# A change to a kernel

A Trainium2 kernel in raw Bass. Each change is traced through the code before it is run; then its result is given, and at the end why.

## The inputs

From the reference program:

~~~python
D_MODEL = 1024
BATCH = 1
SEQ = 512
DEPTH = 2
H_ATTN = 8
D_ATTN = 64
ATTN_QK = H_ATTN * 2 * D_ATTN
ATTN_V = H_ATTN * 2 * D_ATTN
Q_BLOCK = 128
N_BUCKETS = 32
MAX_DISTANCE = 128
H_MLSTM = 4
DK_MLSTM = 128
DV_MLSTM = 256
MLSTM_QK = H_MLSTM * DK_MLSTM
MLSTM_V = H_MLSTM * DV_MLSTM
N_MLSTM_GATES = 4
CONV_WIDTH = 3
MLSTM_CHUNK = 64
D_FF = ((8 * D_MODEL // 3 + 255) // 256) * 256
EPS = 1e-6
SPLIT_SIZES = (ATTN_QK, ATTN_QK, ATTN_V, MLSTM_QK, MLSTM_QK, MLSTM_V, MLSTM_V,
               N_MLSTM_GATES * H_MLSTM, D_MODEL, D_MODEL)
D_IN = 2 * ATTN_QK + ATTN_V + 2 * MLSTM_QK + 2 * MLSTM_V + N_MLSTM_GATES * H_MLSTM + 2 * D_MODEL
kernel_name = 'hybrid_diffattn_mlstm_encoder'
_drawn_inputs = setup_inputs
def setup_inputs(seed: int = 0) -> dict:
    key = jax.random.key(seed)
    ks = jax.random.split(key, 24)
    nrm = jax.random.normal
    D = D_MODEL
    def gain(k, n):
        return 1.0 + 0.05 * nrm(k, (DEPTH, n), jnp.float32)
    ib = 0.1 * nrm(ks[13], (DEPTH, 2, H_MLSTM), jnp.float32)
    fb = jnp.linspace(3.0, 6.0, H_MLSTM, dtype=jnp.float32) + 0.1 * nrm(ks[14], (DEPTH, 2, H_MLSTM), jnp.float32)
    return {
        'x': nrm(ks[0], (BATCH, SEQ, D), jnp.float32),
        'rel_bias': 0.5 * nrm(ks[1], (N_BUCKETS, H_ATTN), jnp.float32),
        'ln_mix_pre': gain(ks[2], D),
        'ln_mix_post': gain(ks[3], D),
        'ln_ffn_pre': gain(ks[4], D),
        'ln_ffn_post': gain(ks[5], D),
        'w_in': nrm(ks[6], (DEPTH, D, D_IN), jnp.float32) * D ** -0.5,
        'lambda_q1': 0.1 * nrm(ks[7], (DEPTH, D_ATTN), jnp.float32),
        'lambda_k1': 0.1 * nrm(ks[8], (DEPTH, D_ATTN), jnp.float32),
        'lambda_q2': 0.1 * nrm(ks[9], (DEPTH, D_ATTN), jnp.float32),
        'lambda_k2': 0.1 * nrm(ks[10], (DEPTH, D_ATTN), jnp.float32),
        'attn_subln': gain(ks[11], 2 * D_ATTN),
        'mlstm_conv': nrm(ks[12], (DEPTH, CONV_WIDTH, 2 * MLSTM_QK), jnp.float32) * CONV_WIDTH ** -0.5,
        'mlstm_gate_bias': jnp.concatenate([ib, fb], axis=1),
        'mlstm_norm': gain(ks[15], MLSTM_V),
        'w_branch_attn': nrm(ks[16], (DEPTH, ATTN_V, D), jnp.float32) * ATTN_V ** -0.5,
        'w_branch_mlstm': nrm(ks[17], (DEPTH, MLSTM_V, D), jnp.float32) * MLSTM_V ** -0.5,
        'w_out': nrm(ks[18], (DEPTH, D, D), jnp.float32) * D ** -0.5,
        'w_gate_up': nrm(ks[19], (DEPTH, D, 2 * D_FF), jnp.float32) * D ** -0.5,
        'w_down': nrm(ks[20], (DEPTH, D_FF, D), jnp.float32) * D_FF ** -0.5,
    }
def setup_inputs(seed=0):
    import zlib
    import numpy as np
    out = dict(_drawn_inputs(seed))
    spreads = {}
    factors = {'lambda_q2': 3.392}
    for name, (base, spread) in spreads.items():
        noise = np.random.default_rng([zlib.crc32(name.encode()), seed]).standard_normal(out[name].shape)
        drawn = base * np.exp(spread * noise) if base else spread * noise
        out[name] = __import__('jax').numpy.asarray(drawn.astype(out[name].dtype))
    for name, factor in factors.items():
        out[name] = (out[name] * factor).astype(out[name].dtype)
    return out
~~~

## The kernel

This version passes the check below. Parts that the changes do not touch are left out, as marked.

~~~python
import math
from contextlib import ExitStack, contextmanager
import concourse.bass as bass
from concourse import mybir
F32 = mybir.dt.float32
F32R = mybir.dt.float32r
ALU = mybir.AluOpType
ACT = mybir.ActivationFunctionType
P = 128
D = 1024
T = 512
KC = D // P
TB = T // P
HA = 8
DA = 64
HM = 4
DK = 128
DV = 256
DFF = 2816
FC = DFF // P
# ... lines 21 to 24 left out
U_GATE = 0
U_ATT = U_GATE + 2
U_MLSTM = U_ATT + 3 * HA
U_MERGE = U_MLSTM + 6 * HM
U_OUT = U_MERGE + 4 * KC
U_FFN = U_OUT + KC
U_DOWN = U_FFN + 2 * FC
UNITS = U_DOWN + 3 * KC
RAW_SLOTS = 4
SPLIT_SLOTS = 2
# ... lines 35 to 42 left out
TOEP_SIZE = (P + 1) * 2 * T
class Count:
    def __init__(self):
        self.base, self.k = 0, 0
    def next(self, n=1):
        self.k += n
        return self.base + self.k
    def now(self):
        return self.base + self.k
# ... lines 52 to 62 left out
def hybrid_encoder(nc, depth, x_in, stream, small_in, rel_in, onehot_in, rows_dram, toep_dram, out):
    ctx = ExitStack()
    with ctx:
        sem = lambda name: ctx.enter_context(nc.semaphore(name))
        free = [nc.sbuf_base + (-nc.sbuf_base) % 64]
        def place(name, shape, dt, at=None):
            n = 4
            for s in shape[1:]:
                n *= s
            n += -n % 64
            off = free[0] if at is None else at
            if at is None:
                free[0] += n
            return nc.alloc_sbuf_tensor_at(name, shape, dt, offset=off), off + n
        def new(name, shape, dt=F32):
            return place(name, shape, dt)[0]
        ident = new("ident", [P, P])
        ones = new("ones", [P, T])
# ... lines 81 to 83 left out
        mask_fw = new("mask_fw", [P, P])
        mask_bw = new("mask_bw", [P, P])
        small_all = new("small_all", [P, depth, SMALL])
        small = new("small", [P, SMALL])
        lam = new("lam", [P, 8])
        raw = [new(f"raw{i}", [P, D]) for i in range(RAW_SLOTS)]
        w_hi = [new(f"w_hi{i}", [P, D], F32R) for i in range(SPLIT_SLOTS)]
        w_lo = [new(f"w_lo{i}", [P, D], F32R) for i in range(SPLIT_SLOTS)]
        x = new("x", [P, KC, T])
        h_at = free[0]
        h_hi = new("h_hi", [P, KC, T], F32R)
        h_lo = new("h_lo", [P, KC, T], F32R)
        y, _ = place("y", [P, KC, T], F32, h_at)
# ... lines 97 to 102 stand in the diff
        m_at = free[0]
        m_hi = new("m_hi", [P, KC, T], F32R)
# ... lines 105 to 109 left out
        s_tile = [new(f"s{i}", [P, T]) for i in range(8)]
        q_t = [new(f"q_t{i}", [P, T]) for i in range(2)]
# ... lines 112 to 118 stand in the diff
        for i in range(2):
            t_, at = place(f"v_tok{i}", [P, TB, P], F32, at)
            v_tok.append(t_)
        for i in range(TB):
            t_, at = place(f"a_t{i}", [P, T], F32, at)
            a_t.append(t_)
        for i in range(2):
            t_, at = place(f"bias{i}", [P, TOEP], F32, at)
            bias.append(t_)
        at = work_at
        gates = []
# ... lines 130 to 133 left out
        at = work_at
# ... lines 135 to 138 left out
        masked, masked_at = [], at
# ... lines 140 to 142 left out
        qm, at = place("qm", [P, T], F32, at)
        km, at = place("km", [P, T], F32, at)
# ... lines 145 to 148 left out
        vm, at = place("vm", [P, TB, DV + 1], F32, at)
# ... lines 150 to 153 left out
        hm, at = place("hm", [P, TB, DV], F32, at)
        hp, at = place("hp", [P, 8], F32, at)
        hg, at = place("hg", [P, 2, 2, TB], F32, at)
        sel, at = place("sel", [P, 2, P], F32, at)
        dn, at = place("dn", [P, 4, TB], F32, at)
        assert at <= nc.sbuf_usable_end, at
        free[0] = max(free[0], at)
        at = work_at
        g_hi, at = place("g_hi", [P, KC, T], F32R, at)
        g_lo, at = place("g_lo", [P, KC, T], F32R, at)
# ... lines 164 to 169 left out
        f_hi, at = place("f_hi", [P, FC, T], F32R, mix_at)
        f_lo, at = place("f_lo", [P, FC, T], F32R, at)
        sil = []
        for i in range(2):
            t_, at = place(f"sil{i}", [P, T], F32, at)
            sil.append(t_)
        pf, at = place("pf", [P, T], F32, at)
        assert at <= nc.sbuf_usable_end, at
        onehot, at = place("onehot", [N_BUCKETS, 2 * T], F32, work_at)
        relt, at = place("relt", [N_BUCKETS, HA], F32, at)
        rows, at = place("rows", [HA, 2 * T], F32, at)
        pj = [ctx.enter_context(nc.psum_tensor(f"pj{i}", [P, T], F32)) for i in range(2)]
        sc = [ctx.enter_context(nc.psum_tensor(f"sc{i}", [P, T], F32)) for i in range(2)]
        tp = [ctx.enter_context(nc.psum_tensor(f"tp{i}", [P, T], F32)) for i in range(2)]
        oa = ctx.enter_context(nc.psum_tensor("oa", [P, T], F32))
        mi = ctx.enter_context(nc.psum_tensor("mi", [P, T], F32))
        s_raw = [sem(f"raw_full{i}") for i in range(RAW_SLOTS)]
        s_hi = sem("w_hi_done")
        s_split = sem("w_split_done")
        s_unit = [sem(f"unit_done{i}") for i in range(2)]
        s_pj_free = [sem(f"pj_free{i}") for i in range(2)]
        s_sc_free = [sem(f"sc_free{i}") for i in range(2)]
        s_tp_free = [sem(f"tp_free{i}") for i in range(2)]
        s_oa_free = sem("oa_free")
        s_mi_free = sem("mi_free")
# ... lines 195 to 200 stand in the diff
        s_sq = sem("square_ready")
        s_squsd = sem("square_summed")
# ... lines 203 to 205 left out
        s_h = sem("h_chunk_ready")
        s_act = sem("act_chain")
# ... lines 208 to 220 left out
        s_vtr = sem("v_transposed")
        s_vtok = sem("v_tokens_ready")
        s_sc = sem("scores_done")
        s_max = sem("row_max_ready")
        s_exp = sem("exp_ready")
        s_a = sem("a_ready")
        s_atr = sem("a_transposed")
        s_at = sem("a_t_ready")
        s_pv = sem("pv_done")
        s_sqa = sem("head_square_ready")
        s_ssa = sem("head_square_summed")
        s_ra = sem("head_rinv_ready")
        s_ao = sem("head_output_ready")
        s_hpar = sem("mlstm_head_params_ready")
        s_bc = sem("stabiliser_broadcast")
        s_mask = sem("masked_ready")
        s_dexp = sem("decay_ready")
        s_cv = sem("conv_ready")
        s_qm = sem("silu_ready")
# ... lines 240 to 251 left out
        s_sg = sem("merge_sigmoid_ready")
        s_mg = sem("merged_ready")
# ... lines 254 to 259 stand in the diff
        block = ctx.enter_context(nc.Block())
        @block.sync
# ... lines 262 to 267 stand in the diff
                    sp.dma_start(raw[s][:], stream[bass.ds(i * RAW_SLOTS + s, 1), :, :].rearrange("a p n -> (a p) n")).then_inc(s_raw[s], 16)
        @block.gpsimd
        def _(pool):
            pool.memset(ident[:], 0.0).then_inc(s_pool, 1)
            pool.memset(mask_fw[:], 0.0).then_inc(s_pool, 1)
            pool.memset(mask_bw[:], 0.0).then_inc(s_pool, 1)
            pool.memset(ones[:], 1.0).then_inc(s_const, 1)
# ... lines 275 to 301 left out
        def _(pe):
            pj_use = [Count(), Count()]
            sc_use = [Count(), Count()]
            tp_use = [Count(), Count()]
            oa_use, mi_use = Count(), Count()
# ... lines 307 to 313 stand in the diff
            pe.wait_ge(s_in, 64)
            for i in range(2):
# ... lines 316 to 351 stand in the diff
            def taken(bank):
# ... lines 353 to 382 stand in the diff
                         oa_use: 2, mi_use: 2, hparn: 1, qmn: 1, vmtokn: 2, amn: 1, hnn: 1}
            per_layer = {pj_use[0]: 71, pj_use[1]: 71,
# ... lines 385 to 391 stand in the diff
                pe.wait_ge(s_lam_in, lamn.next())
# ... lines 393 to 401 stand in the diff
                    pe.wait_ge(s_ready, cnt.next())
# ... lines 403 to 429 stand in the diff
                        taken(e)
                        for j in range(TB):
                            mm = pe.transpose(tp[e][:, j * P:(j + 1) * P], vm_t[e][:, j * P:(j + 1) * P], ident[:])
                        mm.then_inc(s_vmtr, 1)
                    pe.wait_ge(s_qm, qmn.next())
                    for jb in range(TB):
                        pe.wait_ge(s_sc_free[jb % 2], sc_use[jb % 2].next())
# ... lines 437 to 453 left out
                    for e in range(2):
                        pe.wait_ge(s_sc_free[e], sc_use[e].next())
                        for tb in range(TB):
                            mm = pe.transpose(sc[e][:, tb * P:(tb + 1) * P], hm[:, tb, e * P:(e + 1) * P], ident[:])
                        mm.then_inc(s_htr, 1)
                mon.next(2 * HM)
                with loop(pe, KC, {pj_use[0]: 2, pj_use[1]: 2}) as i:
                    tile(l, U_MERGE, h_hi, h_lo, i * 4)
                    tile(l, U_MERGE + 1, h_hi, h_lo, i * 4)
                    pe.wait_ge(s_mo, mon.now())
                    tile(l, U_MERGE + 2, a_hi, a_lo, i * 4)
                    tile(l, U_MERGE + 3, m_hi, m_lo, i * 4)
# ... lines 466 to 478 stand in the diff
                pe.wait_ge(s_ff, ffn.next(FC))
                for j in range(KC):
                    pe.wait_ge(s_pj_free[j % 2], pj_use[j % 2].next())
# ... lines 482 to 490 stand in the diff
            def link(ins):
# ... lines 492 to 497 stand in the diff
            act.dma_start(relt[:], rel_in).then_inc(s_in, 16)
            act.dma_start(small_all[:], small_in.rearrange("l p c -> p l c")).then_inc(s_in, 16)
            act.wait_ge(s_const, 7)
            for i in range(2):
# ... lines 502 to 513 stand in the diff
                act.activation(sq[k % 2][:], src, ACT.Square).then_inc(s_sq, 1)
            def rinv_from_mi(width, ready):
                link(act.activation(rinv[:], mi[:], ACT.Ln, scale=1.0 / width, bias=eps[:]))
                act.sem_inc(s_mi_free, 1)
                act.activation(rinv[:], rinv[:], ACT.Exp, scale=-0.5).then_inc(ready, 1)
            def norm_before():
                for k in range(KC):
                    act.wait_ge(s_x, xn.next())
                    square(x[:, k, :], k)
                act.wait_ge(s_squsd, squsd.next(KC))
                rinv_from_mi(D, s_rinv)
                for k in range(KC):
                    act.wait_ge(s_hf, hfn.next())
                    act.activation(h_hi[:, k, :], hf[k % 3][:], ACT.Copy).then_inc(s_hhi, 1)
# ... lines 528 to 535 stand in the diff
                ins = act.activation(dst, pj[u % 2][:], func, scale=scale, bias=bias_ap)
                if done is None:
                    ins.then_inc(s_pj_free[u % 2], 1)
                else:
                    link(ins)
                    act.sem_inc(s_pj_free[u % 2], 1)
                    act.sem_inc(done, 1)
            def load_bias(h, passed, b):
                act.dma_start(bias[b][:], toep_dram[bass.ds(passed + h, 1), P - 1:P - 1 + P * 2 * T].rearrange(
                    "a (p n) -> (a p) n", p=P)[:, 0:TOEP]).then_inc(s_bias[b], 16)
            tpi = [0]
            def from_tp(dst, done, cnt, s_full):
# ... lines 548 to 552 left out
                act.sem_inc(done, 1)
            def qkv(l, h, extra):
                p = h % 2
                u = U_ATT + 3 * h
                evac(l, u, extra, q_t[p][:], scale=DA ** -0.5)
                evac(l, u + 1, extra, k_t[p][:])
                evac(l, u + 2, extra, v_t[:])
            def v_tokens(p):
# ... lines 561 to 567 stand in the diff
                act.wait_ge(s_lam_sum, lamn.next())
                link(act.activation(lam[:, 2:4], mi[:, 0:2], ACT.Exp))
                act.sem_inc(s_mi_free, 1)
                act.sem_inc(s_lam_exp, 1)
# ... lines 572 to 574 left out
                link(act.activation(g_abs[:], g_f[:], ACT.Abs))
                link(act.activation(g_abs[:], g_abs[:], ACT.Exp, scale=-1.0))
# ... lines 577 to 613 stand in the diff
                        act.wait_ge(s_mask, maskn.next())
                        for jb in range(TB):
# ... lines 616 to 619 left out
                            if rest.stop > rest.start:
                                act.activation(tile_[:, rest], tp[d][:, rest], ACT.Exp, bias=b)
                            last = act.activation(tile_[:, me], masked[d][:, jb, :], ACT.Exp, bias=b)
# ... lines 623 to 632 stand in the diff
                        act.wait_ge(s_vmtr, vmtrn.next())
                        link(act.activation(vm[:, :, e * P:(e + 1) * P],
                                            tp[e][:].rearrange("p (b n) -> p b n", b=TB), ACT.Copy))
                        act.sem_inc(s_tp_free[e], 1)
                        act.sem_inc(s_vmtok, 1)
                    evac(l, U_MLSTM + 4, h * 3, sig_o[0][:], func=ACT.Sigmoid)
                    for tb in range(TB):
                        act.wait_ge(s_hm, hmn.next())
                        last = act.activation(sq[tb // 2][:, tb % 2 * DV:(tb % 2 + 1) * DV], hm[:, tb, :], ACT.Square, accum_out=dn[:, 2, tb:tb + 1])
# ... lines 642 to 658 left out
            act.wait_ge(s_x, xn.next(KC))
# ... lines 660 to 662 left out
        def _(dve):
            chain = Count()
            def link(ins):
# ... lines 666 to 672 stand in the diff
                return t_[:, bass.ds(i, 1), :].rearrange("p a t -> p (a t)")
            def norm_before(g):
                dve.wait_ge(s_rinv, rinvn.next())
                def low(k):
                    dve.wait_ge(s_hhi, hhin.next())
                    dve.tensor_tensor(h_lo[:, k, :], hf[k % 3][:], h_hi[:, k, :].bitcast(F32),
                                      ALU.subtract).then_inc(s_h, 1)
# ... lines 680 to 688 left out
            def norm_after(l, last_units, g):
                for j, u in enumerate(last_units):
                    dve.wait_ge(s_unit[u % 2], unit(l, u))
# ... lines 692 to 707 stand in the diff
            with loop(dve, depth, per_layer) as l:
                link(dve.tensor_scalar(small[:], small_all[:, bass.ds(l, 1), :].rearrange("p a c -> p (a c)"),
                                       1.0, None, ALU.mult))
                dve.tensor_tensor(lam[:, 0:2], small[:, C_LQ1:C_LQ1 + 2], small[:, C_LK1:C_LK1 + 2],
                                  ALU.mult).then_inc(s_lam_in, 1)
# ... lines 713 to 728 left out
                dve.tensor_tensor(g_fm[:], cum_f[:], m_run[:], ALU.add).then_inc(s_gfm, 1)
                dve.tensor_scalar(neg_m[:], m_run[:], -1.0, None, ALU.mult).then_inc(s_grel, 1)
# ... lines 731 to 739 stand in the diff
                        dve.memset(junk[:], 0.0)
                        link(dve.tensor_tensor_reduce(out=s_tile[t][:], in0=sc[t % 2][:],
                                                      in1=bias[b][:, T - P - qb * P:2 * T - P - qb * P],
                                                      scale=1.0, scalar=-3e38, op0=ALU.add, op1=ALU.max,
                                                      accum_out=stat[:, 0, t:t + 1]))
# ... lines 745 to 772 stand in the diff
                        for d in range(2):
                            dve.tensor_scalar(hg[:, g, d, :], src[:, :, bass.ds(h + 32 * d, 1)].rearrange("p b a -> p (b a)"),
                                              1.0, None, ALU.mult)
                    dve.memset(vm[:, :, DV:DV + 1], 1.0)
                    for d in range(2):
# ... lines 778 to 787 stand in the diff
                        link(dve.tensor_scalar(cv[:], bank[:], hp[:, 3 * j + 1:3 * j + 2], None, ALU.mult))
                        link(dve.scalar_tensor_tensor(out=cv[:, 1:T], in0=bank[:, 0:T - 1], scalar=hp[:, 3 * j:3 * j + 1],
                                                      in1=cv[:, 1:T], op0=ALU.mult, op1=ALU.add))
                        link(dve.scalar_tensor_tensor(out=cv[:, 0:T - 1], in0=bank[:, 1:T],
                                                      scalar=hp[:, 3 * j + 2:3 * j + 3],
# ... lines 793 to 798 stand in the diff
                        for d in range(2):
                            r = slice(jb * P, T) if d == 0 else slice(0, (jb + 1) * P)
                            t_ = d_tile[4 * d + jb]
                            last = dve.scalar_tensor_tensor(out=t_[:, r], in0=sc[jb % 2][:, r], scalar=DK ** -0.5,
                                                            in1=t_[:, r], op0=ALU.mult, op1=ALU.mult)
                        if jb < TB - 1:
                            last.then_inc(s_sc_free[jb % 2], 1)
# ... lines 806 to 808 left out
                    for tb in range(TB):
                        dve.wait_ge(s_num, numn.next(2))
                        f, b_ = (oa, mi) if tb % 2 == 0 else (tp[0], tp[1])
                        for d, bank in enumerate((f, b_)):
                            last = dve.tensor_scalar(dn[:, d, tb:tb + 1], bank[:, DV:DV + 1], -1.0,
# ... lines 814 to 941 left out
    rows_dram = nc.dram_tensor("rows_scratch", (HA, 2 * T), F32, kind="Internal").ap()
    toep_dram = nc.dram_tensor("toeplitz_scratch", (HA, TOEP_SIZE), F32, kind="Internal").ap()
# ... lines 944 to 947 left out
~~~

## The check

Each version is built for the chip and then run in the instruction-level simulator with its race detector on. The run must end, and the outputs must be finite and agree with the reference within bounds. A version can fail by a data race, a semaphore race, a deadlock, NaN or inf, wrong values, a read of memory that it has not written, or a refusal by the build. The simulator fills memory that was never written with NaN and refuses most reads of bytes that still belong to an earlier tile.

## Change 1, to the kernel above

~~~diff
--- before.py
+++ after.py
@@ -97,6 +97,7 @@
         sq = [new(f"sq{i}", [P, T]) for i in range(2)]
         hf = [new(f"hf{i}", [P, T]) for i in range(3)]
         rinv = new("rinv", [P, T])
+        acc = hf[2]
         mix_at = free[0]
         a_hi = new("a_hi", [P, KC, T], F32R)
         a_lo = new("a_lo", [P, KC, T], F32R)
@@ -112,7 +113,7 @@
         k_t = [new(f"k_t{i}", [P, T]) for i in range(2)]
         v_t = new("v_t", [P, T])
         sqa = new("sqa", [P, T])
-        stat = new("stat", [P, 4, 8])
+        stat = new("stat", [P, 5, 8])
         junk = new("junk", [P, 1])
         at = m_at
         v_tok, a_t, bias = [], [], []
@@ -195,6 +196,7 @@
         s_const = sem("const_done")
         s_in = sem("inputs_in")
         s_rel = sem("rel_rows_done")
+        s_rows = sem("rows_copied")
         s_rowd = sem("rows_in_dram")
         s_toep = sem("toeplitz_in_dram")
         s_x = sem("x_chunk_ready")
@@ -254,6 +256,10 @@
         s_sil = sem("silu_gate_ready")
         s_ff = sem("ffn_chunk_ready")
         s_y = sem("y_ready")
+        s_sqy = sem("output_square_ready")
+        s_sqacc = sem("output_square_added")
+        s_acc = sem("output_squares_ready")
+        s_accsum = sem("output_squares_summed")
         s_out = sem("out_written")
         def unit(l, u, extra=0):
             return l * (UNITS // 2) + (u // 2 + 1) + extra
@@ -262,6 +268,12 @@
         def _(sp):
             for s in range(RAW_SLOTS):
                 sp.dma_start(raw[s][:], stream[s]).then_inc(s_raw[s], 16)
+            sp.wait_ge(s_rows, 1)
+            sp.dma_start(rows_dram, rows[:]).then_inc(s_rowd, 16)
+            sp.wait_ge(s_rowd, 16)
+            for h in range(HA):
+                skew = bass.AP(toep_dram.tensor, h * TOEP_SIZE, [[2 * T + 1, P], [1, 2 * T]])
+                sp.dma_start(skew, rows_dram[h:h + 1, :].to_broadcast([P, 2 * T])).then_inc(s_toep, 16)
             with sp.Fori(1, depth * UNITS // RAW_SLOTS) as i:
                 for s in range(RAW_SLOTS):
                     sp.wait_ge(s_split, i * RAW_SLOTS + (s + 1 - RAW_SLOTS))
@@ -307,7 +319,7 @@
             sqn, hn, vtokn, an, atn, sqan = (Count() for _ in range(6))
             lamn, greln, gemn = Count(), Count(), Count()
             hparn, qmn, vmtokn, amn, hnn = (Count() for _ in range(5))
-            mon, mgn, ffn = Count(), Count(), Count()
+            mon, mgn, ffn, accn = Count(), Count(), Count(), Count()
             for s in [*s_pj_free, *s_sc_free, *s_tp_free, s_oa_free, s_mi_free]:
                 pe.sem_inc(s, 1)
             pe.wait_ge(s_const, 7)
@@ -316,36 +328,49 @@
                 pe.wait_ge(s_sc_free[i], sc_use[i].next())
                 mm = pe.matmul(sc[i][0:HA, :], relt[:], onehot[:, i * T:(i + 1) * T], start=True, stop=True)
                 mm.then_inc(s_rel, 1)
-            def product(l, u, uoff, bank, hi, lo, blocks, k0=0, first=True, last=True, chunk_wait=None):
+            def block_product(bank, b, k, hi, lo, kk, first, last):
+                w = slice(k * P, (k + 1) * P)
+                pe.matmul(pj[bank][:], w_hi[b][:, w], hi[:, kk, :], start=first, stop=False)
+                pe.matmul(pj[bank][:], w_hi[b][:, w], lo[:, kk, :], start=False, stop=False)
+                return pe.matmul(pj[bank][:], w_lo[b][:, w], hi[:, kk, :], start=False, stop=last)
+            def product(l, u, uoff, bank, hi, lo, blocks, k0=0, first=True, last=True, at_chunk=None, chunk0=0):
                 b = u % 2
                 pe.wait_ge(s_split, l * UNITS + uoff + (u + 1))
                 for k in range(blocks):
-                    if chunk_wait is not None:
-                        pe.wait_ge(s_h, chunk_wait.next())
-                    w = slice(k * P, (k + 1) * P)
-                    pe.matmul(pj[bank][:], w_hi[b][:, w], hi[:, k0 + k, :], start=first and k == 0, stop=False)
-                    pe.matmul(pj[bank][:], w_hi[b][:, w], lo[:, k0 + k, :], start=False, stop=False)
-                    mm = pe.matmul(pj[bank][:], w_lo[b][:, w], hi[:, k0 + k, :], start=False,
-                                   stop=last and k == blocks - 1)
+                    for work in (at_chunk or {}).get(chunk0 + k, ()):
+                        work()
+                    mm = block_product(bank, b, k, hi, lo, k0 + k, first and k == 0, last and k == blocks - 1)
                 mm.then_inc(s_unit[b], 1)
-            def tile(l, u, hi, lo, uoff=0, chunk_wait=None):
+            def tile(l, u, hi, lo, uoff=0, at_chunk=None, chunk0=0):
                 pe.wait_ge(s_pj_free[u % 2], pj_use[u % 2].next())
-                product(l, u, uoff, u % 2, hi, lo, KC, chunk_wait=chunk_wait)
-            def sum_square(k, sqn):
+                product(l, u, uoff, u % 2, hi, lo, KC, at_chunk=at_chunk, chunk0=chunk0)
+            def tile_pair(l, u):
+                for d in range(2):
+                    pe.wait_ge(s_pj_free[d], pj_use[d].next())
+                    pe.wait_ge(s_split, l * UNITS + (u + d + 1))
+                for k in range(KC):
+                    pe.wait_ge(s_h, hn.next())
+                    for d in range(2):
+                        mm = block_product(d, d, k, h_hi, h_lo, k, k == 0, k == KC - 1)
+                        if k == KC - 1:
+                            mm.then_inc(s_unit[d], 1)
+            def sum_square(k):
                 if k == 0:
                     pe.wait_ge(s_mi_free, mi_use.next())
                 pe.wait_ge(s_sq, sqn.next())
                 pe.matmul(mi[:], ones[:, 0:P], sq[k % 2][:], start=k == 0, stop=k == KC - 1).then_inc(s_squsd, 1)
-            def proj(l, h, hoff=0):
+            def sum_output():
+                pe.wait_ge(s_acc, accn.next())
+                pe.wait_ge(s_mi_free, mi_use.next())
+                pe.matmul(mi[:], ones[:, 0:P], acc[:], start=True, stop=True).then_inc(s_accsum, 1)
+            def proj(l, h, hoff=0, at_chunk=None):
                 for j in range(3):
-                    tile(l, U_ATT + 3 * h + j, h_hi, h_lo, 3 * hoff)
+                    tile(l, U_ATT + 3 * h + j, h_hi, h_lo, 3 * hoff, at_chunk, j * KC)
             tpi = [0]
-            def transpose4(srcs, done, ready, ready_sem):
+            def transpose4(srcs, done):
                 b = tpi[0] % 2
                 tpi[0] += 1
                 pe.wait_ge(s_tp_free[b], tp_use[b].next())
-                if ready_sem is not None:
-                    pe.wait_ge(ready_sem, ready)
                 for j, src in enumerate(srcs):
                     mm = pe.transpose(tp[b][:, j * P:(j + 1) * P], src, ident[:])
                 mm.then_inc(done, 1)
@@ -353,30 +378,45 @@
                 pe.wait_ge(s_pj_free[bank], pj_use[bank].now() + 1)
             def v_transpose(h):
                 taken(h % 2)
-                transpose4([v_t[:, j * P:(j + 1) * P] for j in range(TB)], s_vtr, None, None)
-            def scores(p):
-                taken(0)
-                taken(1)
-                for t in range(8):
-                    qb, c = t // 2, t % 2
-                    pe.wait_ge(s_sc_free[t % 2], sc_use[t % 2].next())
+                transpose4([v_t[:, j * P:(j + 1) * P] for j in range(TB)], s_vtr)
+            def scores(p, qb):
+                for c in range(2):
+                    pe.wait_ge(s_sc_free[c], sc_use[c].next())
                     r = slice(c * DA, (c + 1) * DA)
-                    pe.matmul(sc[t % 2][:], q_t[p][r, qb * P:(qb + 1) * P], k_t[p][r, :],
+                    pe.matmul(sc[c][:], q_t[p][r, qb * P:(qb + 1) * P], k_t[p][r, :],
                               start=True, stop=True).then_inc(s_sc, 1)
-            def attend(p):
-                for kb in range(TB):
-                    transpose4([s_tile[2 * qb][:, kb * P:(kb + 1) * P] for qb in range(TB)], s_atr,
-                               an.next(TB) if kb == 0 else None, s_a if kb == 0 else None)
-                pe.wait_ge(s_vtok, vtokn.next())
-                pe.wait_ge(s_oa_free, oa_use.next())
-                for kb in range(TB):
-                    pe.wait_ge(s_at, atn.next())
-                    mm = pe.matmul(oa[:], v_tok[p][:, kb, :], a_t[kb][:], start=kb == 0, stop=kb == TB - 1)
-                mm.then_inc(s_pv, 1)
+            def a_transpose(kb):
+                if kb == 0:
+                    pe.wait_ge(s_a, an.next(TB))
+                transpose4([s_tile[2 * qb][:, kb * P:(kb + 1) * P] for qb in range(TB)], s_atr)
+            def values(p, kb):
+                if kb == 0:
+                    pe.wait_ge(s_vtok, vtokn.next())
+                    pe.wait_ge(s_oa_free, oa_use.next())
+                pe.wait_ge(s_at, atn.next())
+                mm = pe.matmul(oa[:], v_tok[p][:, kb, :], a_t[kb][:], start=kb == 0, stop=kb == TB - 1)
+                if kb == TB - 1:
+                    mm.then_inc(s_pv, 1)
             def head_sum():
                 pe.wait_ge(s_sqa, sqan.next())
                 pe.wait_ge(s_mi_free, mi_use.next())
                 pe.matmul(mi[:], ones[:, 0:P], sqa[:], start=True, stop=True).then_inc(s_ssa, 1)
+            def step(l, h, hoff=0, before=True):
+                p = h % 2
+                at = {2: [lambda: v_transpose(h)]}
+                for qb in range(TB):
+                    at.setdefault(8 + 4 * qb, []).append(lambda qb=qb: scores(p, qb))
+                if before:
+                    for kb in range(TB):
+                        at.setdefault(4 + kb, []).append(lambda kb=kb: a_transpose(kb))
+                        at.setdefault(6 + kb, []).append(lambda kb=kb: values(1 - p, kb))
+                    at[14] = [head_sum]
+                if h < HA - 1:
+                    proj(l, h + 1, hoff, at)
+                else:
+                    for c in sorted(at):
+                        for work in at[c]:
+                            work()
             per_pair = {pj_use[0]: 3, pj_use[1]: 3, sc_use[0]: 8, sc_use[1]: 8, tp_use[0]: 5, tp_use[1]: 5,
                         oa_use: 2, mi_use: 2, vtokn: 2, an: 8, atn: 8, sqan: 2}
             per_mlstm = {pj_use[0]: 3, pj_use[1]: 3, sc_use[0]: 3, sc_use[1]: 3, tp_use[0]: 4, tp_use[1]: 4,
@@ -385,7 +425,7 @@
                          sc_use[0]: 32 + 4 * 3 + 1, sc_use[1]: 32 + 4 * 3 + 1,
                          tp_use[0]: 20 + 4 * 4, tp_use[1]: 20 + 4 * 4,
                          oa_use: 8 + 4 * 2, mi_use: 4 + 1 + 8 + 4 * 2,
-                         sqn: 32, hn: 16, vtokn: 8, an: 32, atn: 32, sqan: 8, lamn: 1,
+                         sqn: 16, accn: 2, hn: 16, vtokn: 8, an: 32, atn: 32, sqan: 8, lamn: 1,
                          greln: 1, gemn: 1, hparn: 4, qmn: 4, vmtokn: 8, amn: 4, hnn: 4,
                          mon: 8, mgn: 8, ffn: FC}
             with loop(pe, depth, per_layer) as l:
@@ -393,9 +433,8 @@
                 pe.wait_ge(s_mi_free, mi_use.next())
                 pe.matmul(mi[:, 0:2], ones[:, 0:P], lam[:, 0:2], start=True, stop=True).then_inc(s_lam_sum, 1)
                 for k in range(KC):
-                    sum_square(k, sqn)
-                tile(l, U_GATE, h_hi, h_lo, chunk_wait=hn)
-                tile(l, U_GATE + 1, h_hi, h_lo)
+                    sum_square(k)
+                tile_pair(l, U_GATE)
                 proj(l, 0)
                 for i, (src, s_ready, cnt) in enumerate([(g_rel, s_grel, greln), (g_abs, s_gem, gemn)]):
                     pe.wait_ge(s_sc_free[i], sc_use[i].next())
@@ -403,27 +442,24 @@
                     for j in range(TB):
                         mm = pe.transpose(sc[i][:, j * P:(j + 1) * P], src[:, j * P:(j + 1) * P], ident[:])
                     mm.then_inc(s_gtr, 1)
-                v_transpose(0)
-                def step(h, hoff, more):
-                    p = h % 2
-                    scores(p)
-                    if more:
-                        proj(l, h + 1, hoff)
-                    attend(p)
-                    if more:
-                        v_transpose(h + 1)
-                    head_sum()
+                step(l, 0, before=False)
                 with loop(pe, HA // 2 - 1, per_pair) as i:
-                    step(0, i * 2, True)
-                    step(1, i * 2, True)
-                step(HA - 2, 0, True)
-                step(HA - 1, 0, False)
+                    step(l, 1, i * 2)
+                    step(l, 2, i * 2)
+                step(l, HA - 1)
+                for kb in range(TB):
+                    a_transpose(kb)
+                for kb in range(TB):
+                    values(1, kb)
+                head_sum()
                 with loop(pe, HM, per_mlstm) as h:
+                    for j in range(2):
+                        tile(l, U_MLSTM + j, h_hi, h_lo, h * 6)
                     pe.wait_ge(s_hpar, hparn.next())
                     for d, bank in enumerate(tp):
                         pe.wait_ge(s_tp_free[d], tp_use[d].next())
                         pe.matmul(bank[:], sel[:, d, :], neg_m[:], start=True, stop=True).then_inc(s_bc, 1)
-                    for j in range(4):
+                    for j in range(2, 4):
                         tile(l, U_MLSTM + j, h_hi, h_lo, h * 6)
                     for e in range(2):
                         pe.wait_ge(s_tp_free[e], tp_use[e].next())
@@ -466,13 +502,10 @@
                 pe.wait_ge(s_mg, mgn.next(8))
                 for j in range(KC):
                     tile(l, U_OUT + j, g_hi, g_lo)
-                    if j >= 1:
-                        sum_square(j - 1, sqn)
-                sum_square(KC - 1, sqn)
+                sum_output()
                 for k in range(KC):
-                    sum_square(k, sqn)
-                tile(l, U_FFN, h_hi, h_lo, chunk_wait=hn)
-                tile(l, U_FFN + 1, h_hi, h_lo)
+                    sum_square(k)
+                tile_pair(l, U_FFN)
                 with loop(pe, FC - 1, {pj_use[0]: 1, pj_use[1]: 1}) as i:
                     tile(l, U_FFN + 2, h_hi, h_lo, i * 2)
                     tile(l, U_FFN + 3, h_hi, h_lo, i * 2)
@@ -482,9 +515,7 @@
                     for part, blocks in enumerate((8, 8, FC - 16)):
                         product(l, U_DOWN + 3 * j + part, 0, j % 2, f_hi, f_lo, blocks, 8 * part,
                                 part == 0, part == 2)
-                    if j >= 1:
-                        sum_square(j - 1, sqn)
-                sum_square(KC - 1, sqn)
+                sum_output()
         @block.scalar
         def _(act):
             chain = Count()
@@ -492,6 +523,7 @@
                 ins.then_inc(s_act, 1)
                 act.wait_ge(s_act, chain.next())
             squsd, xn, hfn, lamn, gfmn, vtrn, maxn, atrn, pvn, ssan, aon = (Count() for _ in range(11))
+            sqaccn, accsumn = Count(), Count()
             hparn, bcn, maskn, cvn, vmtrn, hmn, mon, mgn, ffn, yn = (Count() for _ in range(10))
             act.dma_start(x[:], x_in.rearrange("(k p) t -> p k t", p=P)).then_inc(s_in, 16)
             act.dma_start(onehot[:], onehot_in).then_inc(s_in, 16)
@@ -502,12 +534,7 @@
                 act.wait_ge(s_rel, i + 1)
                 link(act.activation(rows[:, i * T:(i + 1) * T], sc[i][0:HA, :], ACT.Copy))
                 act.sem_inc(s_sc_free[i], 1)
-            act.dma_start(rows_dram, rows[:]).then_inc(s_rowd, 16)
-            act.wait_ge(s_rowd, 16)
-            for h in range(HA):
-                skew = bass.AP(toep_dram.tensor, h * TOEP_SIZE, [[2 * T + 1, P], [1, 2 * T]])
-                act.dma_start(skew, rows_dram[h:h + 1, :].to_broadcast([P, 2 * T])).then_inc(s_toep, 16)
-            act.wait_ge(s_toep, 16 * HA)
+            act.sem_inc(s_rows, 1)
             def square(src, k):
                 if k >= 2:
                     act.wait_ge(s_squsd, squsd.now() + (k - 1))
@@ -528,8 +555,11 @@
             def norm_after():
                 for j in range(KC):
                     act.wait_ge(s_y, yn.next())
-                    square(y[:, j, :], j)
-                act.wait_ge(s_squsd, squsd.next(KC))
+                    if j >= 2:
+                        act.wait_ge(s_sqacc, sqaccn.now() + (j - 1))
+                    act.activation(sq[j % 2][:], y[:, j, :], ACT.Square).then_inc(s_sqy, 1)
+                sqaccn.next(KC)
+                act.wait_ge(s_accsum, accsumn.next())
                 rinv_from_mi(D, s_rinv)
             def evac(l, u, extra, dst, done=None, func=ACT.Copy, scale=1.0, bias_ap=0.0):
                 act.wait_ge(s_unit[u % 2], unit(l, u, extra))
@@ -561,7 +591,7 @@
                 from_tp(v_tok[p][:].rearrange("p b n -> p (b n)"), s_vtok, vtrn, s_vtr)
             per_pair = {chain: 2 * (1 + 4 + 1), maxn: 16, vtrn: 2, atrn: 8, pvn: 2, ssan: 2, aon: 2}
             per_mlstm = {chain: 7, hparn: 1, bcn: 2, maskn: 2, cvn: 2, vmtrn: 2, hmn: TB, mon: 2}
-            per_layer = {chain: 84, squsd: 32, xn: 16, hfn: 16, lamn: 1,
+            per_layer = {chain: 84, squsd: 16, sqaccn: 16, accsumn: 2, xn: 16, hfn: 16, lamn: 1,
                          gfmn: 1, vtrn: 8, maxn: 64, atrn: 32, pvn: 8, ssan: 8, aon: 8, hparn: 4, bcn: 8, maskn: 8,
                          cvn: 8, vmtrn: 8, hmn: 4 * TB, mon: 8, mgn: 8, ffn: FC, yn: 16}
             with loop(act, depth, per_layer) as l:
@@ -577,37 +607,60 @@
                 act.activation(g_abs[:], g_abs[:], ACT.Ln, bias=one[:]).then_inc(s_gln, 1)
                 act.wait_ge(s_gfm, gfmn.next())
                 act.activation(g_abs[:], g_fm[:], ACT.Exp, scale=-1.0).then_inc(s_gem, 1)
+                act.wait_ge(s_toep, 16 * HA)
                 load_bias(0, 0, 0)
-                load_bias(1, 0, 1)
                 qkv(l, 0, 0)
-                v_tokens(0)
-                def step(h, passed, more, bias_more):
+                def step(h, pairs=0, before=True):
                     p = h % 2
-                    for t in range(8):
+                    u = U_ATT + 3 * (h + 1)
+                    def exp(t):
                         act.wait_ge(s_max, maxn.next())
                         act.activation(s_tile[t][:], s_tile[t][:], ACT.Exp, bias=stat[:, 1, t:t + 1],
                                        accum_out=stat[:, 2, t:t + 1]).then_inc(s_exp, 1)
-                    if bias_more:
-                        load_bias(h + 2, passed, p)
-                    if more:
-                        qkv(l, h + 1, passed // 2 * 3 if isinstance(passed, int) else pairs[0] * 3)
+                    if h < HA - 1:
+                        load_bias(h + 1, pairs * 2, 1 - p)
+                    v_tokens(p)
+                    if before:
+                        values_in()
+                    if h < HA - 1:
+                        evac(l, u, pairs * 3, q_t[1 - p][:], scale=DA ** -0.5)
+                    if before:
+                        head_square()
+                    for t in range(4):
+                        exp(t)
+                    if before:
+                        head_rinv()
+                    if h < HA - 1:
+                        evac(l, u + 1, pairs * 3, k_t[1 - p][:])
+                    for t in range(4, 8):
+                        exp(t)
+                    if h < HA - 1:
+                        evac(l, u + 2, pairs * 3, v_t[:])
+                    if before:
+                        act.wait_ge(s_ao, aon.next())
+                def values_in():
                     for kb in range(TB):
                         from_tp(a_t[kb][:], s_at, atrn, s_atr)
+                def head_square():
                     act.wait_ge(s_pv, pvn.next())
                     act.activation(sqa[:], oa[:], ACT.Square).then_inc(s_sqa, 1)
-                    if more:
-                        v_tokens(1 - p)
+                def head_rinv():
                     act.wait_ge(s_ssa, ssan.next())
                     rinv_from_mi(2 * DA, s_ra)
-                    act.wait_ge(s_ao, aon.next())
-                pairs = [0]
+                step(0, before=False)
                 with loop(act, HA // 2 - 1, per_pair) as i:
-                    pairs[0] = i
-                    step(0, i * 2, True, True)
-                    step(1, i * 2, True, True)
-                step(HA - 2, 0, True, False)
-                step(HA - 1, 0, False, False)
+                    step(1, i)
+                    step(2, i)
+                step(HA - 1)
+                values_in()
+                head_square()
+                head_rinv()
+                act.wait_ge(s_ao, aon.next())
                 with loop(act, HM, per_mlstm) as h:
+                    for qk in (qm, km):
+                        act.wait_ge(s_cv, cvn.next())
+                        last = act.activation(qk[:], qk[:], ACT.Silu)
+                    last.then_inc(s_qm, 1)
                     act.wait_ge(s_hpar, hparn.next())
                     for d in range(2):
                         act.wait_ge(s_bc, bcn.next())
@@ -623,10 +676,6 @@
                         link(last)
                         act.sem_inc(s_tp_free[d], 1)
                         act.sem_inc(s_dexp, 1)
-                    for qk in (qm, km):
-                        act.wait_ge(s_cv, cvn.next())
-                        last = act.activation(qk[:], qk[:], ACT.Silu)
-                    last.then_inc(s_qm, 1)
                     evac(l, U_MLSTM + 2, h * 3, vm_t[0][:])
                     evac(l, U_MLSTM + 3, h * 3, vm_t[1][:])
                     for e in range(2):
@@ -666,7 +715,7 @@
                 ins.then_inc(s_dve, 1)
                 dve.wait_ge(s_dve, chain.next())
             rinvn, hhin, gln, gtr, scn, expn, ran, lamn, gifn = (Count() for _ in range(9))
-            hn = Count()
+            hn, sqyn, atrn = Count(), Count(), Count()
             biasn = [Count(), Count()]
             bcn, dexpn, stn, numn, rmn, htrn, son, sgn, siln = (Count() for _ in range(9))
             def at(t_, i):
@@ -692,16 +741,23 @@
                     link(dve.tensor_scalar(y[:, j, :], pj[j % 2][:], 1.0, None, ALU.mult))
                     dve.sem_inc(s_pj_free[j % 2], 1)
                     dve.sem_inc(s_y, 1)
+                    dve.wait_ge(s_sqy, sqyn.next())
+                    if j == 0:
+                        link(dve.tensor_scalar(acc[:], sq[0][:], 1.0, None, ALU.mult))
+                    else:
+                        link(dve.tensor_tensor(acc[:], acc[:], sq[j % 2][:], ALU.add))
+                    dve.sem_inc(s_sqacc, 1)
+                dve.sem_inc(s_acc, 1)
                 dve.wait_ge(s_rinv, rinvn.next())
                 for k in range(KC):
                     link(dve.scalar_tensor_tensor(out=hf[k % 2][:], in0=y[:, k, :], scalar=small[:, g + k:g + k + 1],
                                                   in1=rinv[:], op0=ALU.mult, op1=ALU.mult))
                     dve.tensor_tensor(x[:, k, :], x[:, k, :], hf[k % 2][:], ALU.add).then_inc(s_x, 1)
-            per_pair = {chain: 2 * (8 + 2 + 4 + 2), scn: 16, expn: 16, ran: 2, biasn[0]: 16, biasn[1]: 16}
+            per_pair = {chain: 2 * (8 + 3 * 4 + 2), scn: 16, expn: 16, ran: 2, atrn: 8, biasn[0]: 16, biasn[1]: 16}
             per_mlstm = {chain: 3 * 2 + 1 + 5 * 4 + 2 * 2, bcn: 2, dexpn: 2, stn: 4, numn: 8, rmn: 1, htrn: 2, son: 1}
-            per_layer = {chain: 391, rinvn: 4, hhin: 16, gln: 1, gtr: 2, scn: 64, expn: 64, ran: 8, lamn: 1, gifn: 1,
+            per_layer = {chain: 455, rinvn: 4, hhin: 16, gln: 1, gtr: 2, scn: 64, expn: 64, ran: 8, lamn: 1, gifn: 1,
                          biasn[0]: 64, biasn[1]: 64, bcn: 8, dexpn: 8, stn: 16, numn: 32, rmn: 4, htrn: 8,
-                         son: 4, sgn: 16, siln: FC, hn: 16}
+                         son: 4, sgn: 16, siln: FC, hn: 16, sqyn: 16, atrn: 28}
             dve.wait_ge(s_const, 7)
             dve.wait_ge(s_in, 64)
             dve.sem_inc(s_x, KC)
@@ -731,9 +787,29 @@
                 for i, dst in enumerate((gcol, ecol)):
                     dve.wait_ge(s_gtr, gtr.next())
                     dve.tensor_copy(dst[:].rearrange("p b n -> p (b n)"), sc[i][:]).then_inc(s_sc_free[i], 1)
-                def step(h, passed):
+                def combine(qb):
+                    p0, p1 = s_tile[2 * qb], s_tile[2 * qb + 1]
+                    dve.wait_ge(s_exp, expn.next(2))
+                    link(dve.reciprocal(stat[:, 3, 2 * qb:2 * qb + 2], stat[:, 2, 2 * qb:2 * qb + 2]))
+                    link(dve.tensor_scalar(stat[:, 4, qb:qb + 1], stat[:, 3, 2 * qb + 1:2 * qb + 2], lam[:, 5:6],
+                                           None, ALU.mult))
+                    link(dve.tensor_scalar(p1[:], p1[:], stat[:, 4, qb:qb + 1], None, ALU.mult))
+                    dve.scalar_tensor_tensor(out=p0[:], in0=p0[:], scalar=stat[:, 3, 2 * qb:2 * qb + 1],
+                                             in1=p1[:], op0=ALU.mult, op1=ALU.add).then_inc(s_a, 1)
+                def head_output(h):
+                    dve.wait_ge(s_ra, ran.next())
+                    dve.scalar_tensor_tensor(out=at(a_hi, h), in0=oa[:], scalar=lam[:, 6:7], in1=rinv[:],
+                                             op0=ALU.mult, op1=ALU.mult)
+                    link(dve.scalar_tensor_tensor(out=hf[0][:], in0=oa[:], scalar=lam[:, 6:7], in1=rinv[:],
+                                                  op0=ALU.mult, op1=ALU.mult))
+                    dve.sem_inc(s_oa_free, 1)
+                    link(dve.tensor_tensor(at(a_lo, h), hf[0][:], at(a_hi, h).bitcast(F32), ALU.subtract))
+                    dve.sem_inc(s_ao, 1)
+                def step(h, passed=0, before=True):
                     b = h % 2
                     dve.wait_ge(s_bias[b], biasn[b].next(16))
+                    if before:
+                        dve.wait_ge(s_atr, atrn.next(TB))
                     for t in range(8):
                         qb = t // 2
                         dve.wait_ge(s_sc, scn.next())
@@ -745,28 +821,17 @@
                         dve.sem_inc(s_sc_free[t % 2], 1)
                         dve.tensor_scalar(stat[:, 1, t:t + 1], stat[:, 0, t:t + 1], -1.0, None,
                                           ALU.mult).then_inc(s_max, 1)
-                    dve.wait_ge(s_exp, expn.next(8))
-                    link(dve.reciprocal(stat[:, 3, :], stat[:, 2, :]))
-                    link(dve.tensor_scalar(stat[:, 1, 0:TB], stat[:, 3, 1:8:2], lam[:, 5:6], None, ALU.mult))
-                    for qb in range(TB):
-                        p0, p1 = s_tile[2 * qb], s_tile[2 * qb + 1]
-                        link(dve.tensor_scalar(p1[:], p1[:], stat[:, 1, qb:qb + 1], None, ALU.mult))
-                        dve.scalar_tensor_tensor(out=p0[:], in0=p0[:], scalar=stat[:, 3, 2 * qb:2 * qb + 1],
-                                                 in1=p1[:], op0=ALU.mult, op1=ALU.add).then_inc(s_a, 1)
-                    dve.wait_ge(s_ra, ran.next())
-                    dve.scalar_tensor_tensor(out=at(a_hi, passed + h), in0=oa[:], scalar=lam[:, 6:7], in1=rinv[:],
-                                             op0=ALU.mult, op1=ALU.mult)
-                    link(dve.scalar_tensor_tensor(out=hf[0][:], in0=oa[:], scalar=lam[:, 6:7], in1=rinv[:],
-                                                  op0=ALU.mult, op1=ALU.mult))
-                    dve.sem_inc(s_oa_free, 1)
-                    link(dve.tensor_tensor(at(a_lo, passed + h), hf[0][:], at(a_hi, passed + h).bitcast(F32),
-                                           ALU.subtract))
-                    dve.sem_inc(s_ao, 1)
+                        if t % 2 == 1 and t >= 3:
+                            combine(qb - 1)
+                        if t == 3 and before:
+                            head_output(passed + (h - 1))
+                    combine(TB - 1)
+                step(0, before=False)
                 with loop(dve, HA // 2 - 1, per_pair) as i:
-                    step(0, i * 2)
                     step(1, i * 2)
-                step(HA - 2, 0)
-                step(HA - 1, 0)
+                    step(2, i * 2)
+                step(HA - 1)
+                head_output(HA - 1)
                 with loop(dve, HM, per_mlstm) as h:
                     dve.tensor_scalar(hp[:], small[:, bass.ds(h * 8 + C_HEAD, 8)], 1.0, None, ALU.mult)
                     for g, src in enumerate((gcol, ecol)):
@@ -778,10 +843,6 @@
                         last = dve.tensor_scalar(sel[:, d, :], ident[:, bass.ds(h + 32 * d, 1)].to_broadcast([P, P]),
                                                  1.0, None, ALU.mult)
                     last.then_inc(s_hpar, 1)
-                    for d, mask in enumerate((mask_fw, mask_bw)):
-                        dve.wait_ge(s_bc, bcn.next())
-                        dve.tensor_tensor(masked[d][:], tp[d][:].rearrange("p (b n) -> p b n", b=TB),
-                                          mask[:].unsqueeze(1).to_broadcast([P, TB, P]), ALU.add).then_inc(s_mask, 1)
                     for j, cv in enumerate((qm, km)):
                         bank = pj[j]
                         dve.wait_ge(s_unit[j], unit(l, U_MLSTM + j, h * 3))
@@ -793,6 +854,10 @@
                                                       in1=cv[:, 0:T - 1], op0=ALU.mult, op1=ALU.add))
                         dve.sem_inc(s_pj_free[j], 1)
                         dve.sem_inc(s_cv, 1)
+                    for d, mask in enumerate((mask_fw, mask_bw)):
+                        dve.wait_ge(s_bc, bcn.next())
+                        dve.tensor_tensor(masked[d][:], tp[d][:].rearrange("p (b n) -> p b n", b=TB),
+                                          mask[:].unsqueeze(1).to_broadcast([P, TB, P]), ALU.add).then_inc(s_mask, 1)
                     dve.wait_ge(s_dexp, dexpn.next(2))
                     for jb in range(TB):
                         dve.wait_ge(s_st, stn.next())
~~~

### Trace

**Step 1, the hunks in order.**
- `acc = hf[2]` is an alias. `stat` grows from [P,4,8] to [P,5,8].
- New semaphores: `s_rows`, `s_sqy`, `s_sqacc`, `s_acc`, `s_accsum`.
- SP queue: the `rows` → `rows_dram` → `toep_dram` DMAs move here from ACT.
- PE: `block_product` and `at_chunk` hooks, `tile_pair`, `sum_output`. `scores` is split by `qb`, `attend` by `kb`, and `step` interleaves them with the next head's `proj`.
- PE MLSTM: units 0 and 1 now precede the `neg_m` broadcast into `tp`.
- ACT: the copy into `rows` ends with `s_rows`. The `s_toep` wait moves to just before `load_bias(0, 0, 0)`. `norm_after`, `step` and the silu order change.
- DVE: squares are added into `acc`; `combine`, `head_output` and a wait on `s_atr` are added; constants become chain 455 and atrn 28; the mask add moves after the convolution.

**Step 2, the norm_after path.** ACT writes `sq[j % 2]` and increments `s_sqy`. DVE waits for it, adds with a link, then increments `s_sqacc`. For j = 2 ACT waits for base+1, so `sq[0]` has been read; for j = 7 it waits for base+6, so `sq[1]` from j = 5 has been read. Entering j = 0, the last reader is PE in `norm_before`, covered by `squsd.next(KC)`. `acc` is read by PE after `s_acc`. DVE next writes only `hf[0]` and `hf[1]`, and does so after `s_rinv`, which follows `s_accsum`. Operands are [P,T] fp32 in SBUF, which is legal.

**Step 3, DVE link count.** Each head now has 8 + 3·4 + 2 = 22 links, up from 16, so 8 heads add 48. Two norm_after calls add 16. 391 + 64 = 455 agrees.

**Step 4, does `atrn: 28` disagree with the increments?** PE raises `s_atr` 8·4 = 32 times per layer, while DVE waits in steps 1 to 7 only, 7·4 = 28. In layer 1, step 1 therefore waits for 28+4 = 32, a value reached in layer 0, although head 0's transposes bring it to 36. The wait is stale. What else protects `s_tile`? PE issues `a_transpose` at chunks 4 to 7 and `scores(p, 0)` at chunk 8. The Trainium skill's TensorE page states that matmuls complete in program order. DVE overwrites `s_tile[0]` only after that score's `s_sc`, so the overwrite stays ordered. The stale wait harms nothing, and `s_atr` has one incrementer.

**Step 5, PE attention order and inputs.** In `step(0)`, the q tile of head 1 (unit 5, bank 1) starts and chunk 2 runs `taken(0)`: head 0's v is unit 4, bank 0, so the right evacuation is awaited. Head 7's v is unit 25, bank 1, and `taken(1)` fits. Scores no longer wait for both banks. For head 7, k is unit 24, bank 0, evacuated on ACT before v. ACT is a strict FIFO and v's evacuation carries the increment, so k has been written. An overwrite of `q_t[1-p]` needs the q unit of head h+1, which PE finishes after head h-1's scores.

**Step 6, can the interleaving deadlock?** Step 1:
- Chunk 4 needs `s_a` = 4, given by `combine(3)` of step 0. Those exps need scores at chunk 20 of step 0, whose tile on bank 1 needs only q's evacuation, issued before any exp.
- ACT in step 1 runs `v_tokens`, four `from_tp`, q evacuation (done after chunk 7), then `head_square`, which needs values at chunk 9. PE reaches that without waiting on exps.
- Exps 0 to 3 need chunk 12; `head_rinv` needs chunk 14; k's evacuation needs chunk 15. DVE awaits `s_ra` after t = 3 and its `combine(0)`, and exps 0 and 1 are available by then.

The middle pair repeats this. In step 7 the hooks run in sorted order with no tiles between. The tail adds 4 transposes, giving 1 + 10 per trip over three trips + 5 + 4 = 40, 20 per `tp` bank.

**Step 7, bias slots.** `step(1, i)` loads head 2i+2 into `bias[0]`, and `step(2, i)` loads 2i+3 into `bias[1]`. The previous reader in the target slot was awaited through that head's eight `s_max` waits. The `s_toep` wait precedes the first load.

**Step 8, what else did the removed early `s_toep` wait protect?** It also held ACT until the DMA out of `rows` had ended. The placement is `onehot, at = place("onehot", [N_BUCKETS, 2 * T], F32, work_at)`, 4096 bytes, then `relt`, 64 bytes, then `rows`, 4096 bytes. So `rows` covers work_at+4160 to work_at+8256 on partitions 0 to 7. The gate buffers also start there: `at = work_at` followed by `gates = []`. Their placement lines and members are left out. The visible temporaries `g_f`, `g_abs`, `cum_f`, `m_run`, `g_fm` and `g_rel` are the natural members, at 2048 bytes each if they are [P,T]. The third, fourth and part of the fifth would then cover `rows`.

**Step 9, is the DMA's read ordered before those writes?** SP does `sp.wait_ge(s_rows, 1)`, then `sp.dma_start(rows_dram, rows[:]).then_inc(s_rowd, 16)`. The printed waiter on `s_rowd` is SP itself, and the `s_toep` wait on ACT is now late. Gate units 0 and 1 use raw slots 0 and 1, loaded by SP before `s_rows`, so they need no later SP instruction. ACT passes `act.sem_inc(s_rows, 1)`, runs `norm_before` and the gate evacuation (partly left out), then writes `g_abs` twice and again under `s_gfm`. Only afterwards comes `act.wait_ge(s_toep, 16 * HA)`. DVE's `g_fm` is likewise produced before that wait. The first unit depending on SP's later work is unit 4, from the reloaded slot 0, and gate work does not need it. No printed semaphore joins the DMA's completion to these writes. The norm probably lasts longer than a 32 KiB DMA, so the data would likely survive, but the accesses have no ordering edge.

**Step 10, the MLSTM move.** PE produces q and k, DVE convolves, ACT applies silu, then the broadcast and masks follow on all three engines. DVE sends `s_hpar` before the convolution, so PE is not blocked. `masked`, `qm` and `km` are placed one after another. No fault appears.

**Step 11, `tile_pair`.** The two open groups lie in separate banks `pj[0]` and `pj[1]`, so one start flag does not clear the other's bits. `hn` advances 8 per call, 16 per layer.

**Step 12, weighing.** The one surviving fault is the read of `rows` by SP's DMA against gate writes in the shared `work_at` space. A race detector would report it early in layer 0, before any output exists. The doubt lies in the unprinted gate placement and in whether the detector judges by ordering or by time. The stale `s_atr` wait is covered by PE order. The forecast is a data race.

Verdict before the run: it fails with a data race (chance of passing: 27 in 100).

### Result

The version failed with a data race.

~~~text
RaceCondition: Single-core race (core 0)
WRITE(g_abs_110) without proper synchronization with prior op READ(rows_151) that updates rows_in_dram to 16, but this WRITE only waited on rows_in_dram >= 0. The prior op is SDMA packets on HWDGE queue of SP (qSPDynamicHW) engines 0,1,2,3,4,5,6,7 (#4 on engine 0).
Prior Instruction I-160 :  SP DMACopy wait:S[rows_copied]>=1 out=[dt.float32@rows_scratch_set:[[1024, 8], [1, 1024]]] in=[dt.float32@rows_151_set:[[1024, 8], [1, 1024]]] queue=qSPDynamicHW mode=Copy oob_is_err=True cce_op=AluOpType.bypass single_packet=False ant_dge_precooked=True  update:S[rows_in_dram]+=16
Current Instruction I-2774 : ACT Activation out=[dt.float32@g_abs_110_set:[[512, 128], [1, 512]]] in=[dt.float32@g_f_109_set:[[512, 128], [1, 512]], 0, 1, 0] func=ActivationFunctionType.Abs  update:S[act_chain]++1
~~~

## Trying a fix

Steps 8 and 9 found this. The WRITE is ACT's Abs into `g_abs_110`, I-2774; the READ of `rows_151` is SP's I-160, whose completion raises `rows_in_dram` to 16, while ACT waited only for 0. ACT must wait for 16 before its first gate write, so ahead of the layer loop.

~~~diff
--- before.py
+++ after.py
@@ -536,4 +536,5 @@
                 act.sem_inc(s_sc_free[i], 1)
             act.sem_inc(s_rows, 1)
+            act.wait_ge(s_rowd, 16)
             def square(src, k):
                 if k >= 2:
~~~

`s_rowd` gets one increment of 16, so the wait means the read of `rows` has ended. It precedes all of ACT's layer work and, likely, DVE's gate writes that depend on it, as before the change. No cycle arises: `s_rows` is raised first. The DMAs stay on SP and the `s_toep` wait stays late. No count or space changes. The main risk is a fault hidden later, in the interleaved attention or the stale `s_atr` wait, which PE order covers. Chance of passing: 83 in 100.

The patched version failed with a data race.

~~~text
RaceCondition: Single-core race (core 0)
READ(hp_134) without proper synchronization with prior op WRITE(hp_134) which is DVE instruction #440, but this READ is only synchronized with DVE instructions through #439.
Prior Instruction I-4338 : DVE TensorScalarPtr out=[dt.float32@hp_134_set:[[8, 128], [1, 8]]] in=[dt.float32@small_57_set:R[DVE_tmp_4345][[73, 128], [1, 8]], 1] op0=AluOpType.mult reverse0=False op1=AluOpType.bypass reverse1=False apply_transpose=False is_tensor_scalar_addr=False is_scalar_tensor_tensor=False is_tensor_tensor_scan=False negate_second_output=False 
[cut]
~~~

### A second try, on top of the first

The first fault is gone: the check no longer reports `g_abs` and now stops in a second race that it hid, in the MLSTM move. The print is cut before the reader's instruction. I-4338, DVE #440, copies `small` into `hp` and carries no increment; the READ is synchronized only through #439. The reader is the convolution, whose `cv` product takes `hp[:, 3 * j + 1:3 * j + 2]` as scalar. Before the change the mask adds stood between: DVE's `s_hpar` increment, PE's broadcast and DVE's wait on `s_bc` proved the copy complete. The hunk that moves the mask adds behind the convolution removed that edge; the remaining `s_unit` wait does not follow `s_hpar`. The copy needs its own link, one per head: 31 to 32 per trip and, with HM = 4, 455 to 459 per layer.

~~~diff
--- before.py
+++ after.py
@@ -756,6 +756,6 @@
                     dve.tensor_tensor(x[:, k, :], x[:, k, :], hf[k % 2][:], ALU.add).then_inc(s_x, 1)
             per_pair = {chain: 2 * (8 + 3 * 4 + 2), scn: 16, expn: 16, ran: 2, atrn: 8, biasn[0]: 16, biasn[1]: 16}
-            per_mlstm = {chain: 3 * 2 + 1 + 5 * 4 + 2 * 2, bcn: 2, dexpn: 2, stn: 4, numn: 8, rmn: 1, htrn: 2, son: 1}
-            per_layer = {chain: 455, rinvn: 4, hhin: 16, gln: 1, gtr: 2, scn: 64, expn: 64, ran: 8, lamn: 1, gifn: 1,
+            per_mlstm = {chain: 1 + 3 * 2 + 1 + 5 * 4 + 2 * 2, bcn: 2, dexpn: 2, stn: 4, numn: 8, rmn: 1, htrn: 2, son: 1}
+            per_layer = {chain: 459, rinvn: 4, hhin: 16, gln: 1, gtr: 2, scn: 64, expn: 64, ran: 8, lamn: 1, gifn: 1,
                          biasn[0]: 64, biasn[1]: 64, bcn: 8, dexpn: 8, stn: 16, numn: 32, rmn: 4, htrn: 8,
                          son: 4, sgn: 16, siln: FC, hn: 16, sqyn: 16, atrn: 28}
@@ -835,5 +835,5 @@
                 head_output(HA - 1)
                 with loop(dve, HM, per_mlstm) as h:
-                    dve.tensor_scalar(hp[:], small[:, bass.ds(h * 8 + C_HEAD, 8)], 1.0, None, ALU.mult)
+                    link(dve.tensor_scalar(hp[:], small[:, bass.ds(h * 8 + C_HEAD, 8)], 1.0, None, ALU.mult))
                     for g, src in enumerate((gcol, ecol)):
                         for d in range(2):
~~~

The link makes DVE wait for the copy itself before any convolution reads `hp`, in every head. It waits on DVE alone, so it cannot close a cycle. The risk is the arithmetic: one link per head gives 4 per layer, and both constants carry it. `sel`, `hg` and `vm` have printed readers behind `s_hpar` or later waits. The attention part of layer 0 has likely been passed already; the rest of MLSTM, the output norm and layer 1 are untested. Chance of passing: 77 in 100.

The patched version passed the check.

The run confirms both edits together; the patched version was not run on a chip. The patch cures both faults. It gives up the overlap of the `rows` copy with ACT's first norm and keeps the skew DMAs on SP. The try's "`sel`, `hg` and `vm` have printed readers" holds for `sel` alone; for `hg` and `vm` it guessed at left-out lines. That DVE's gate writes follow ACT's new wait rests on left-out lines too. The convolution as the second race's reader is inferred from the code, since the message is cut. `atrn` could still be raised to match 32 increments.

## Why change 1 failed

A compute instruction may overwrite the source of a DMA on SP's queue, as here, only once its engine has waited on something that shows the DMA complete. The rule comes from the first message, and the Trainium skill's DMA page agrees. In the first kernel ACT itself waited on `s_rowd` and `s_toep` before the layer loop.

The second rule: VectorE, when it reads its own earlier result, needs a wait or an explicit drain behind that write. The second message asks for it, and the skill's VectorE page says that the pipeline drain does not make such a read safe. Before the change two waits gave it: PE issued both the broadcast and units 0 and 1 after its `s_hpar` wait, so DVE's waits on `s_bc` and on `s_unit` both stood behind the copy. The change lost both, since PE's units moved ahead of its `s_hpar` wait and DVE's convolution moved ahead of its `s_bc` waits.

A chip has no ordering edge for `rows` either. Corruption is possible there, though the norm probably outlasts a 32 KiB DMA (not run).

The trace in hindsight. The forecast of a data race was right. Steps 8 and 9 decided it. Step 8 guessed the unprinted gate placement; the first message settles it for `g_abs`, and settles the doubt whether the checker judges by ordering.

Step 9's "writes `g_abs` twice" is false: Abs, Exp and Ln make three before the `s_gfm` wait, then one more.

Step 10's "No fault appears" is false: the moved convolution reads `hp` with no wait behind its write. Step 12's "The one surviving fault" is false for the same reason. The first run stopped before this pair, and the second reported it. On a chip several DVE instructions intervene, so a stale read is unlikely (not run).

Step 4's stale wait remains in the patched version, covered by PE order.

To carry over. When a DMA moves to another queue and its completion wait moves later, list every buffer sharing the source's address range, and check that each writer's engine waits on something that follows the DMA's completion. When a block moves ahead of a cross-engine wait, on any engine of the round trip, check which same-engine writes that wait had ordered.
